# Layer B attention: the probabilities of the first four latent heads are turned by vector block transposes and DMAs instead of TensorE transposes

A Trainium2 kernel in Tile, reviewed for correctness before it was run.

## The reference

~~~python
import jax, jax.numpy as jnp
from jax import lax
import numpy as np
D_MODEL = 2048
BATCH = 1
SEQ = 256
DEPTH = 2
N_A = DEPTH // 2
N_B = DEPTH - N_A
MIX_W = D_MODEL
MEM_HEADS = 4
MEM_HEAD_DIM = 128
MEM_W = MEM_HEADS * MEM_HEAD_DIM
CHUNK = 128
G_HEADS = 12
G_DIM = 128
G_W = G_HEADS * G_DIM
MLA_HEADS = 12
NOPE_DIM = 128
ROPE_DIM = 64
V_DIM = 128
Q_RANK = 512
KV_RANK = 512
Q_BLOCK = 128
ROPE_THETA = 10000.0
D_FF = 5632
CONV_W = 3
EPS = 1e-6
kernel_name = "yoco_gmlp_mla_memxattn_convffn"
def rmsnorm(x, g):
    x32 = x.astype(jnp.float32)
    y = x32 * lax.rsqrt(jnp.mean(x32 * x32, axis=-1, keepdims=True) + EPS)
    return (y * g.astype(jnp.float32)).astype(x.dtype)
def rope_tables(positions, dtype):
    inv = 1.0 / (ROPE_THETA ** (jnp.arange(0, ROPE_DIM, 2, dtype=jnp.float32) / ROPE_DIM))
    ang = positions.astype(jnp.float32)[..., None] * inv
    return jnp.cos(ang).astype(dtype), jnp.sin(ang).astype(dtype)
def apply_rope(x, cos, sin):
    x1, x2 = jnp.split(x, 2, axis=-1)
    return jnp.concatenate([x1 * cos - x2 * sin, x2 * cos + x1 * sin], axis=-1)
def spatial_gating(z_u, z_v, g_v, w_sp, b_sp):
    B, S, _ = z_u.shape
    u = jax.nn.gelu(z_u, approximate=False)
    v = rmsnorm(jax.nn.gelu(z_v, approximate=False), g_v)
    vb = v.reshape(B, S // CHUNK, CHUNK, G_HEADS, G_DIM)
    w = w_sp * jnp.tril(jnp.ones((CHUNK, CHUNK), w_sp.dtype))
    sv = jnp.einsum('gts,bnsgc->bntgc', w, vb) + b_sp.T[None, None, :, :, None]
    return u * sv.reshape(B, S, G_W)
def mla_attention(q_lat, g_q_lat, w_uq, w_uk, w_uv, c_kv, k_rope, cos, sin):
    B, S, _ = q_lat.shape
    q = (rmsnorm(q_lat, g_q_lat) @ w_uq).reshape(B, S, MLA_HEADS, NOPE_DIM + ROPE_DIM)
    q_nope = q[..., :NOPE_DIM]
    q_rope = apply_rope(q[..., NOPE_DIM:], cos[:, :, None, :], sin[:, :, None, :])
    n_blk = S // Q_BLOCK
    scale = (NOPE_DIM + ROPE_DIM) ** -0.5
    k_pos = jnp.arange(S)
    def to_blocks(t):
        return jnp.moveaxis(t.reshape(B, n_blk, Q_BLOCK, *t.shape[2:]), 1, 0)
    def block(args):
        qn, qr, i = args
        qa = jnp.einsum('bqhn,rhn->bqhr', qn, w_uk)
        s = (jnp.einsum('bqhr,bkr->bhqk', qa, c_kv)
             + jnp.einsum('bqhp,bkp->bhqk', qr, k_rope)).astype(jnp.float32) * scale
        q_pos = i * Q_BLOCK + jnp.arange(Q_BLOCK)
        s = jnp.where(k_pos[None, :] <= q_pos[:, None], s, -jnp.inf)
        p = jax.nn.softmax(s, axis=-1).astype(c_kv.dtype)
        o_lat = jnp.einsum('bhqk,bkr->bqhr', p, c_kv)
        return jnp.einsum('bqhr,rhv->bqhv', o_lat, w_uv)
    o = lax.map(block, (to_blocks(q_nope), to_blocks(q_rope), jnp.arange(n_blk)))
    return jnp.moveaxis(o, 0, 1).reshape(B, S, MLA_HEADS * V_DIM)
def memory_attention(q_m, mem, g_mem, w_mem_kv):
    B, S, _ = q_m.shape
    M = mem.shape[1]
    q = q_m.reshape(B, S, MEM_HEADS, MEM_HEAD_DIM)
    kv = rmsnorm(mem, g_mem) @ w_mem_kv
    k = kv[..., :MEM_W].reshape(B, M, MEM_HEADS, MEM_HEAD_DIM)
    v = kv[..., MEM_W:].reshape(B, M, MEM_HEADS, MEM_HEAD_DIM)
    s = jnp.einsum('bshd,bmhd->bhsm', q, k).astype(jnp.float32) * (MEM_HEAD_DIM ** -0.5)
    p = jax.nn.softmax(s, axis=-1).astype(v.dtype)
    return jnp.einsum('bhsm,bmhd->bshd', p, v).reshape(B, S, MEM_W)
def conv_ffn(h, w_up, cw, cb, w_down):
    S = h.shape[1]
    a = h @ w_up
    ap = jnp.pad(a, ((0, 0), (CONV_W - 1, 0), (0, 0)))
    c = sum(ap[:, k:k + S] * cw[k] for k in range(CONV_W)) + cb
    gate, val = c[..., :D_FF], c[..., D_FF:]
    return (jax.nn.silu(gate) * val) @ w_down
def setup_inputs(seed: int = 0) -> dict:
    key = jax.random.key(seed)
    ks = jax.random.split(key, 26)
    def nrm(k, shape, scale):
        return jax.random.normal(k, shape, jnp.float32) * scale
    def gain(k, shape):
        return 1.0 + 0.05 * jax.random.normal(k, shape, jnp.float32)
    D = D_MODEL
    return {
        "x": nrm(ks[0], (BATCH, SEQ, D), 1.0),
        "mem": nrm(ks[1], (BATCH, 256, D), 1.0),
        "positions": (jnp.arange(SEQ, dtype=jnp.int32)[None, :]
                      + jax.random.randint(ks[2], (BATCH, 1), 0, 1024, dtype=jnp.int32)),
        "g_mix": gain(ks[3], (DEPTH, D)),
        "g_ffn": gain(ks[4], (DEPTH, D)),
        "g_final": gain(ks[5], (D,)),
        "w_in_a": nrm(ks[6], (N_A, D, 2 * G_W + MEM_W), D ** -0.5),
        "g_v": gain(ks[7], (N_A, G_W)),
        "w_sp": nrm(ks[8], (N_A, G_HEADS, CHUNK, CHUNK), CHUNK ** -0.5),
        "b_sp": 1.0 + 0.1 * jax.random.normal(ks[9], (N_A, G_HEADS, CHUNK), jnp.float32),
        "g_kv": gain(ks[10], (D,)),
        "w_kv_a": nrm(ks[11], (D, KV_RANK + ROPE_DIM), D ** -0.5),
        "g_kv_lat": gain(ks[12], (KV_RANK,)),
        "w_in_b": nrm(ks[13], (N_B, D, Q_RANK + MEM_W), D ** -0.5),
        "g_q_lat": gain(ks[14], (N_B, Q_RANK)),
        "w_uq": nrm(ks[15], (N_B, Q_RANK, MLA_HEADS * (NOPE_DIM + ROPE_DIM)), Q_RANK ** -0.5),
        "w_uk": nrm(ks[16], (N_B, KV_RANK, MLA_HEADS, NOPE_DIM), KV_RANK ** -0.5),
        "w_uv": nrm(ks[17], (N_B, KV_RANK, MLA_HEADS, V_DIM), KV_RANK ** -0.5),
        "g_mem": gain(ks[18], (DEPTH, D)),
        "w_mem_kv": nrm(ks[19], (DEPTH, D, 2 * MEM_W), D ** -0.5),
        "w_out": nrm(ks[20], (DEPTH, MIX_W, D), MIX_W ** -0.5),
        "w_ffn_up": nrm(ks[21], (DEPTH, D, 2 * D_FF), D ** -0.5),
        "conv_w": nrm(ks[22], (DEPTH, CONV_W, 2 * D_FF), CONV_W ** -0.5),
        "conv_b": nrm(ks[23], (DEPTH, 2 * D_FF), 0.01),
        "w_ffn_down": nrm(ks[24], (DEPTH, D_FF, D), D_FF ** -0.5),
    }
def reference(x, mem, positions, g_mix, g_ffn, g_final, w_in_a, g_v, w_sp, b_sp,
              g_kv, w_kv_a, g_kv_lat, w_in_b, g_q_lat, w_uq, w_uk, w_uv,
              g_mem, w_mem_kv, w_out, w_ffn_up, conv_w, conv_b, w_ffn_down):
    cos, sin = rope_tables(positions, x.dtype)
    c_kv = None
    k_rope = None
    for l in range(DEPTH):
        if l == N_A:
            kv = rmsnorm(x, g_kv) @ w_kv_a
            c_kv = rmsnorm(kv[..., :KV_RANK], g_kv_lat)
            k_rope = apply_rope(kv[..., KV_RANK:], cos, sin)
        h = rmsnorm(x, g_mix[l])
        if l < N_A:
            z = h @ w_in_a[l]
            main = spatial_gating(z[..., :G_W], z[..., G_W:2 * G_W], g_v[l], w_sp[l], b_sp[l])
            q_m = z[..., 2 * G_W:]
        else:
            j = l - N_A
            z = h @ w_in_b[j]
            main = mla_attention(z[..., :Q_RANK], g_q_lat[j], w_uq[j], w_uk[j], w_uv[j],
                                 c_kv, k_rope, cos, sin)
            q_m = z[..., Q_RANK:]
        mo = memory_attention(q_m, mem, g_mem[l], w_mem_kv[l])
        x = x + jnp.concatenate([main, mo], axis=-1) @ w_out[l]
        x = x + conv_ffn(rmsnorm(x, g_ffn[l]), w_ffn_up[l], conv_w[l], conv_b[l], w_ffn_down[l])
    return rmsnorm(x, g_final)
_drawn_inputs = setup_inputs
def setup_inputs(seed=0):
    import zlib
    import numpy as np
    out = dict(_drawn_inputs(seed))
    spreads = {}
    factors = {'g_v': 3.061,
     'g_kv': 5.241,
     'g_kv_lat': 5.228,
     'g_q_lat': 8.0,
     'g_mem': 8.0,
     'conv_b': 6.249}
    for name, (base, spread) in spreads.items():
        noise = np.random.default_rng([zlib.crc32(name.encode()), seed]).standard_normal(out[name].shape)
        drawn = base * np.exp(spread * noise) if base else spread * noise
        out[name] = __import__('jax').numpy.asarray(drawn.astype(out[name].dtype))
    for name, factor in factors.items():
        out[name] = (out[name] * factor).astype(out[name].dtype)
    return out
~~~

## The kernel before

This version passed the check below.

Parts that the change does not touch are left out, as marked.

~~~python
import math
from contextlib import ExitStack, nullcontext
import concourse.bass as bass
import concourse.tile as tile
from concourse import mybir
from concourse.masks import make_identity
F32 = mybir.dt.float32
F32R = mybir.dt.float32r
I32 = mybir.dt.int32
BF16 = mybir.dt.bfloat16
AF = mybir.ActivationFunctionType
ALU = mybir.AluOpType
AX = mybir.AxisListType
P = 128
D = 2048
S = 256
NB = D // P
GH = 12
GW = GH * 128
MH = 4
MW = 512
FF = 5632
FB = FF // P
QR = 512
KR = 512
ROPE = 64
HALF = ROPE // 2
THETA = 10000.0
EPS = 1e-6
FF_GROUPS = (4, 4, 3)
PLACE = 19
WARM = 10
def exact_pieces(value, bits, count):
# ... lines 34 to 42 left out
    return pieces
def two_pi_pieces(scale, bits, count):
    from fractions import Fraction
    digits = Fraction(
# ... lines 47 to 61 left out
class Pending(list):
    def some(self):
        for f in self.pop(0) if self else ():
            f()
    def ask(self, steps, counts):
        for n in counts:
            self.append(steps[:n])
            steps = steps[n:]
        assert not steps
class Turn:
    def __init__(self, nc, p, small, n):
        self.nc, self.p, self.n = nc, p, n
        self.small = small.rearrange("p (b n c) -> p b n c", b=4, c=32)
    def squares(self, first, count):
        src = self.p[:, first * P : (first + count) * P].rearrange("p (n b c) -> p n b c", n=count, b=4)
        self.nc.vector.transpose(self.small[:, :, first : first + count, :].rearrange("p b n c -> p n b c"), src)
    def place(self, q, b):
        lanes = lambda i: slice(32 * i, 32 * i + 32)
        out = self.p[lanes(b)].rearrange("p (n q c) -> p n q c", n=self.n, q=4)[:, :, q, :]
        self.nc.sync.dma_start(out=out, in_=self.small[lanes(q), b])
    def places(self):
        return [lambda q=q, b=b: self.place(q, b) for q in range(4) for b in range(4)]
class Kernel:
    def __init__(self, ctx, tc, t, out):
# ... lines 86 to 89 left out
        pool = lambda name, bufs=1, **k: ctx.enter_context(tc.tile_pool(name=name, bufs=bufs, **k))
# ... lines 91 to 97 left out
    def psum(self, dt=F32):
        return self.ps.tile([P, 512], dt, tag="ps", name=self.uid("ps"))
    def tmp(self, pool, shape, tag, bufs=2, dt=F32):
        return pool.tile(shape, dt, tag=tag, name=self.uid(tag), bufs=bufs)
    def chunk(self, src, nk, ncol, gains=None, twice=False, place=PLACE):
        nc, n = self.nc, nk * ncol
        raw = self.wp.tile([P, 1024], F32, tag="raw", name=self.uid("raw"), bufs=4)
        hi = self.wp.tile([P, 1088], F32R, tag="whi", name=self.uid("whi"), bufs=4)
        lo = self.wp.tile([P, 1088], F32R, tag="wlo", name=self.uid("wlo"), bufs=4)
# ... lines 107 to 126 left out
    def both_halves(self, src, gain):
        nc = self.nc
        raw = self.wp.tile([P, 1024], F32, tag="raw", name=self.uid("raw"), bufs=4)
        hi = self.wp.tile([P, 1088], F32R, tag="whi", name=self.uid("whi"), bufs=4)
        lo = self.wp.tile([P, 1088], F32R, tag="wlo", name=self.uid("wlo"), bufs=4)
# ... lines 132 to 143 left out
    def mm_fm(self, jobs):
# ... lines 145 to 148 left out
        for acc, wh, wl, x, first, last in jobs:
            mm(acc, wl, x[:, :S], start=False, stop=last)
    def gemm_fm(self, src, kbs, nblk, rhs, evict, nk=2, gain=None, hooks={}):
        banks = [self.psum() for _ in range(nblk // 2)]
        accs = [bank[:, i * S : (i + 1) * S] for bank in banks for i in range(2)]
# ... lines 154 to 177 left out
    def gemm_tm(self, src, nkb, ncol, lhs, evict, nk=2, gain=None, hooks={}, late=0):
# ... lines 179 to 181 left out
        ET = mybir.EngineType
# ... lines 183 to 216 left out
    def scaled(self, out, acc, r):
        self.nc.vector.tensor_tensor(out, acc, r.rearrange("p (o s) -> p o s", o=1).to_broadcast([P, 2, S]), ALU.mult)
    def split(self, hl, x):
        nc = self.nc
        nc.scalar.activation(hl[:, :S], x, AF.Copy)
        nc.vector.tensor_tensor(hl[:, S:], x, hl[:, :S].bitcast(F32), ALU.subtract)
    def split_pair(self, hl, x):
        nc = self.nc
        nc.scalar.activation(hl[:, :, :S], x, AF.Copy)
        nc.vector.tensor_tensor(hl[:, :, S:], x, hl[:, :, :S].bitcast(F32), ALU.subtract)
    def split_gain(self, hl, x, g):
        nc = self.nc
        nc.scalar.activation(hl[:, :S], x, AF.Copy, scale=g)
# ... lines 230 to 255 left out
    def constants(self):
        nc, cp = self.nc, self.cp
        self.ones = cp.tile([P, P], F32, name="ones")
        nc.vector.memset(self.ones, 1.0)
        self.gT = cp.tile([P, NG], F32, name="gT")
# ... lines 261 to 264 left out
        self.cT = cp.tile([P, 2, 4, FB * 2], F32, name="cT")
# ... lines 266 to 268 left out
    def masks(self):
        nc, cp = self.nc, self.cp
        self.ident = cp.tile([P, P], F32, name="ident")
        make_identity(nc, self.ident)
        self.keep = cp.tile([P, P], F32, name="keep")
# ... lines 274 to 278 left out
        self.fold = cp.tile([P, P], F32, name="fold")
        for h in range(2):
            nc.vector.tensor_tensor(self.fold[:, h * ROPE : (h + 1) * ROPE], i2[:, 0, :], i2[:, 1, :], ALU.add)
        self.mask = cp.tile([P, 3 * P], F32, name="mask")
# ... lines 283 to 293 left out
    def rope_angles(self, rt):
        nc, t = self.nc, self.t
        pi = rt.tile([P, 2], I32, name="pos_i")
        nc.sync.dma_start(out=pi, in_=t["positions"])
        pos = rt.tile([P, 2], F32, name="pos")
        nc.vector.tensor_copy(pos, pi)
        inv = rt.tile([P, HALF], F32, name="inv")
        for i, v in enumerate(INV_FREQ):
            nc.gpsimd.memset(inv[:, i : i + 1], v)
        ang = rt.tile([P, 2, HALF], F32, name="ang")
        for a in range(2):
            nc.vector.tensor_scalar(ang[:, a, :], inv, pos[:, a : a + 1], None, ALU.mult)
        k = rt.tile([P, 2, HALF], F32, name="turns")
# ... lines 307 to 313 left out
        cos = rt.tile([P, 2, P], F32, name="cos")
        sin = rt.tile([P, 2, P], F32, name="sin")
        sn = rt.tile([P, 2, HALF], F32, name="sn")
# ... lines 317 to 327 left out
    def rope_tables(self):
        nc, cp = self.nc, self.cp
        self.cosT = cp.tile([P, S], F32, name="cosT")
        self.sinT = cp.tile([P, S], F32, name="sinT")
# ... lines 332 to 336 left out
        nc.vector.tensor_copy(self.sinT, acc[:, S:])
    def squares(self, total, x, h, pool):
        nc = self.nc
        x = x[:, 4 * h : 4 * h + 4, :]
# ... lines 341 to 364 left out
    def start(self):
        nc, t, tc = self.nc, self.t, self.tc
        self.x = self.ap.tile([P, NB, S], F32, name="xT")
        self.xhl = self.ap.tile([P, NB, 512], F32R, tag="xhl", name=self.uid("xhl"))
        mhl = self.ap.tile([P, NB, 512], F32R, tag="big", name=self.uid("memhl"))
        self.kT = [pool.tile([P, MH, S], F32, name=self.uid("kT")) for pool in (self.mk, self.cp)]
        self.mv = [pool.tile([P, 2, MW], F32, name=self.uid("mv")) for pool in (self.mk, self.cp)]
        self.rt = self.cp.tile([P, 2], F32, name="rt0")
        self.rb = self.tmp(self.cp, [P, S], "rbc", 2)
        with tc.tile_pool(name="st", bufs=1) as st:
            self.gp = st
            mT = st.tile([P, NB, S], F32, name="memT")
            mrt = st.tile([P, 2], F32, name="mrt")
            mrb = st.tile([P, S], F32, name="mrb")
            mparts = st.tile([P, 4, S], F32, name="mparts")
            xparts = st.tile([P, 4, S], F32, name="xparts")
# ... lines 381 to 390 left out
            kept = {}
            def ask(name, parts):
                kept[name] = self.both_sums(parts, st)
            def columns(name, rt):
# ... lines 395 to 405 left out
            accs = [bank[:, i * S : (i + 1) * S] for bank in banks[:2] for i in range(2)]
            hooks = {
                3: sums(mT, mparts, 0), 7: sums(mT, mparts, 1), 8: [call(load, 0)], 10: [call(load, 1)],
                11: sums(mT, mparts, 2), 12: [call(load, 2)], 14: [call(load, 3)], 15: sums(mT, mparts, 3) + [call(ask, "m", mparts)],
            }
            pieces = {1: (1, 1), 2: (2, 2), 4: (4, 4), 8: (8, 4), 12: (12, 4)}
            mm = nc.tensor.matmul
            for k in range(NB):
                wload, parts, hi, lo = self.both_halves(self.rows(w[0], 0, 2 * MW)(k, 1), self.gain("g_mem", k))
                if k == 0:
# ... lines 416 to 421 left out
                    parts(0)
                else:
                    if k in pieces:
                        mem(*pieces[k])
                    order = (1, 0) if k == 1 else (slice(0, 2),)
                    for o in order:
                        wload(o)
                    if k == 1:
                        self.split(mhl[:, 1, :], mT[:, 1, :])
                    elif k % 2 == 0:
                        self.split_pair(mhl[:, k : k + 2, :], mT[:, k : k + 2, :])
                    for o in order:
                        parts(o)
                cols = lambda x, b: x[:, 1, b * P : (b + 1) * P]
                self.mm_fm([(accs[b], cols(hi, b), cols(lo, b), m(k), k == 0 and b % 2 == 0, k == NB - 1 and b % 2 == 1) for b in range(4)])
                for tb in range(2):
                    xh, xl = m(k)[:, tb * P : (tb + 1) * P], m(k)[:, S + tb * P : S + (tb + 1) * P]
                    mm(banks[2 + tb], xh, hi[:, 0], start=k == 0, stop=False)
                    mm(banks[2 + tb], xl, hi[:, 0], start=False, stop=False)
                for tb in range(2):
                    mm(banks[2 + tb], m(k)[:, tb * P : (tb + 1) * P], lo[:, 0], start=False, stop=k == NB - 1)
                for f in hooks.get(k, ()):
                    f()
            late = []
            hooks = (
                {
                    0: [self.masks, call(columns, "m", mrt)],
# ... lines 449 to 452 left out
                {
                    0: [lambda: [f() for f in late], call(operand, 5)], 1: [call(operand, 6)] + sums(self.x, xparts, 0), 2: [call(operand, 7)] + sums(self.x, xparts, 1),
                    3: sums(self.x, xparts, 2), 4: sums(self.x, xparts, 3), 5: [call(ask, "x", xparts)],
                    6: [lambda: nc.sync.dma_start(out=self.cT, in_=t["conv"]), call(columns, "x", self.rt)],
                    7: [call(rows, "x", self.rb)],
                },
            )
            g = lambda k: self.gain("g_mem", NB + k)
            self.gemm_fm(self.rows(w[1], MW, MW), list(range(NB)), MH, m, lambda b, acc: late.append(call(ek, 1, b, acc)), gain=g, hooks=hooks[0])
            self.gemm_tm(self.rows(w[1], 0, MW), NB, MW, m, lambda tb, acc: ev(1, tb, acc), gain=g, hooks=hooks[1])
    def memory_scores(self, l, h, q, pool, p):
        nc = self.nc
        acc = self.psum()
        for sb in range(2):
            nc.tensor.matmul(
                acc[:, sb * S : (sb + 1) * S], q[:, sb * P : (sb + 1) * P], self.kT[l][:, h, :], start=True, stop=True
            )
        scale = 128 ** -0.5
        mx = self.tmp(pool, [P, 2], "mx", 4)
        nc.vector.tensor_reduce(mx, acc.rearrange("p (a m) -> p a m", a=2), AX.X, ALU.max)
        nc.vector.tensor_scalar(mx, mx, -scale, None, ALU.mult)
        a4 = acc.rearrange("p (a m c) -> p a m c", a=2, m=2)
        den = self.tmp(pool, [P, 2], "den", 4)
        for sb in range(2):
            nc.scalar.activation(p[:, sb], a4[:, sb], AF.Exp, bias=mx[:, sb : sb + 1], scale=scale, accum_out=den[:, sb : sb + 1])
        nc.vector.reciprocal(den, den)
        for sb in range(2):
            nc.scalar.activation(p[:, sb], p[:, sb], AF.Copy, scale=den[:, sb : sb + 1])
    def memory_out(self, l, h, pT, hl):
        nc, v = self.nc, self.mv[l]
        o = self.psum()
        for mb in range(2):
            nc.tensor.matmul(o[:, :S], v[:, mb, h * P : (h + 1) * P], pT[:, mb * S : (mb + 1) * S], start=mb == 0, stop=mb == 1)
        self.split(hl[:, GH + h, :], o[:, :S])
    def add_residual(self, j, acc):
        x = self.x[:, j : j + 2, :]
        self.nc.vector.tensor_tensor(x, acc, x, ALU.add)
    def new_hl(self):
        self.xhl = self.ap.tile([P, NB, 512], F32R, tag="xhl", name=self.uid("xhl"))
        self.ssum = self.tmp(self.cp, [P, S], "ssum", 2)
    def next_operand(self, j, gain):
        x = self.x[:, j : j + 2, :]
        if gain is None:
            self.split_pair(self.xhl[:, j : j + 2, :], x)
        else:
            for i in range(2):
                self.split_gain(self.xhl[:, j + i, :], x[:, i, :], gain(j + i))
        self.square_add(self.ssum, x, j == 0, self.cp)
    def w_out(self, l, hl, order, hooks={}):
        self.new_hl()
        def group(g):
            def evict(b, acc):
                self.add_residual(4 * g + b, acc)
                self.next_operand(4 * g + b, lambda j: self.gain("g_ffn", l * NB + j))
            self.gemm_fm(self.rows(self.t["w_out"][l], g * 512, 512), order, 4, lambda k: hl[:, k, :], evict, hooks=hooks if g == 0 else {})
        for g in range(4):
            group(g)
    def ffn(self, l, after=None, to_tokens=None, tokens=None):
# ... lines 511 to 515 left out
        with self.tc.tile_pool(name=self.uid("ff"), bufs=1) as fp:
            g0 = 0
            for part, ng in enumerate(FF_GROUPS):
                h = self.ap.tile([P, NB, 512], F32R, tag="big", name=self.uid("h"))
                def conv(b, acc):
# ... lines 521 to 523 left out
                    for i in range(2):
                        w = lambda j: self.cT[:, l, j, b + i : b + i + 1]
                        nc.scalar.activation(c[:, i, :], a[:, i, :], AF.Identity, scale=w(2), bias=w(3))
                        for j in (1, 0):
                            o = c[:, i, 2 - j :]
                            nc.vector.scalar_tensor_tensor(o, a[:, i, : S - 2 + j], w(j), o, ALU.mult, ALU.add)
                    return c
                for g in range(g0, g0 + ng):
# ... lines 532 to 535 left out
                    def ev(b, acc):
# ... lines 537 to 540 left out
                        self.split_pair(h[:, j : j + 2, :], hv)
                    ks = list(range(NB))
                    extra = [to_tokens.get((g, i), {}) if to_tokens is not None else {} for i in range(2)]
                    self.gemm_fm(self.rows(up, g * 512, 512), ks, 4, lambda k: xhl[:, k, :], eg, hooks=first if g == 0 else extra[0])
                    self.gemm_fm(self.rows(up, FF + g * 512, 512), ks, 4, lambda k: xhl[:, k, :], ev, hooks=extra[1])
                last = part == len(FF_GROUPS) - 1
                if last and l == 0:
                    self.new_hl()
                dn = down[g0 * 512 : (g0 + ng) * 512]
                for j in range(4):
                    src = self.rows(dn, j * 512, 512)
                    if tokens is not None:
                        self.gemm_tm(
                            src, 4 * ng, 512, lambda k: h[:, k, :], lambda tb, acc: tokens(j, tb, acc, last), late=3 if last and j == 3 else 0
                        )
                        continue
                    def ed(b, acc):
                        self.add_residual(4 * j + b, acc)
                        if last:
                            after(4 * j + b)
                    self.gemm_fm(src, list(range(4 * ng)), 4, lambda k: h[:, k, :], ed)
                g0 += ng
    def layer_a(self):
        nc, t, tc = self.nc, self.t, self.tc
        w, xhl, rt, rb = t["w_in_a"][0], self.xhl, self.rt, self.rb
        x = lambda k: xhl[:, k, :]
        ks = list(range(NB))
        with ExitStack() as ctx:
            la = ctx.enter_context(tc.tile_pool(name="la", bufs=1))
            vn = la.tile([P, 2, GW], F32, name="vn")
            vs = la.tile([P, 2, 3], F32, name="vs")
            zhooks = ({2: [lambda: self.rope_angles(la)]}, {4: [self.rope_tables]}, {})
            for c in range(3):
                def evz(tb, acc):
                    cols = slice(c * 512, (c + 1) * 512)
                    nc.scalar.activation(vn[:, tb, cols], acc, AF.Gelu, scale=rt[:, tb : tb + 1])
                    nc.scalar.activation(acc, vn[:, tb, cols], AF.Square, accum_out=vs[:, tb, c : c + 1])
                self.gemm_tm(self.rows(w, GW + c * 512, 512), NB, 512, x, evz, hooks=zhooks[c])
            vt = la.tile([P, 2], F32, name="vt")
            vr = la.tile([P, 2], F32, name="vr")
            nc.vector.tensor_reduce(vt, vs, AX.X, ALU.add)
            self.rstd(vr, vt, GW, self.cp, "rt")
            for tb in range(2):
                nc.vector.tensor_scalar(vn[:, tb, :], vn[:, tb, :], vr[:, tb : tb + 1], None, ALU.mult)
            qm = la.tile([P, MH, S], F32, name="qm")
            wT = la.tile([P, GH, P], F32, name="wT")
            bb = la.tile([P, GH, P], F32, name="bb")
            def spatial_weights():
                nc.sync.dma_start(out=bb, in_=t["b_sp"][0].rearrange("(o g) t -> o g t", o=1).to_broadcast([P, GH, P]))
                nc.sync.dma_start(out=wT, in_=t["w_sp"])
                for g in range(0, GH, 4):
                    mask = self.keep.rearrange("p (o t) -> p o t", o=1).to_broadcast([P, 4, P])
                    nc.vector.tensor_tensor(wT[:, g : g + 4, :], wT[:, g : g + 4, :], mask, ALU.mult)
# ... lines 594 to 603 left out
            def eq(b, acc):
                self.scaled(qm[:, b : b + 2, :], acc, rb)
            hooks = {1: [spatial_weights], **{4 + i: [lambda i=i: gates(3 * i)] for i in range(4)}}
            self.gemm_fm(self.rows(w, 2 * GW, MW), ks, MH, x, eq, hooks=hooks)
            hl = self.ap.tile([P, NB, 512], F32R, tag="big", name=self.uid("mainhl"))
            pm, small = (la.tile([P, MH * 512], F32, name=name) for name in ("pm", "small"))
            turned = Turn(nc, pm, small, 4 * MH)
            def scores(h):
                view = pm[:, 512 * h : 512 * (h + 1)].rearrange("p (m a c) -> p a m c", m=2, a=2)
                self.memory_scores(0, h, qm[:, h, :], la, view)
            def out(h):
                self.memory_out(0, h, pm[:, 512 * h : 512 * (h + 1)], hl)
            each = lambda f, *hs: [lambda h=h: f(h) for h in hs]
            mhooks = {2: each(scores, 0, 1), 4: each(scores, 2, 3) + [lambda: turned.squares(0, 8)]}, {0: [lambda: turned.squares(8, 8)]}, {5: each(out, *range(MH))}
            for c in range(3):
                def eu(b, acc):
# ... lines 620 to 625 left out
                    nc.vector.tensor_tensor(u4, u4, v4, ALU.mult)
                    self.split_pair(hl[:, g : g + 2, :], u)
                if c == 1:
                    self.pending.ask(turned.places(), [0] * 6 + [2] * 8)
                with tc.manual_schedule(engines={mybir.EngineType.SP}) if c else nullcontext():
                    self.gemm_fm(self.rows(w, c * 512, 512), ks, 4, x, eu, hooks=mhooks[c])
            self.w_out(0, hl, [12, 13, 14, 15] + list(range(12)))
    def layer_b(self):
        nc, t, tc = self.nc, self.t, self.tc
# ... lines 635 to 638 left out
        gk = lambda k: self.gain("g_kv", k)
        ks = list(range(NB))
        x = lambda k: xhl[:, k, :]
        mm, tt = nc.tensor.matmul, nc.vector.tensor_tensor
        with tc.tile_pool(name="lb", bufs=1) as lb:
            ctx = ExitStack()
            qhl = lb.tile([P, 4, 512], F32R, name="qhl")
            chl = lb.tile([P, 4, 512], F32R, name="chl")
            krs = lb.tile([P, 2, S], F32R, name="krs")
            qm = lb.tile([P, MH, S], F32, name="qm1")
            lt = ctx.enter_context(tc.tile_pool(name="lt", bufs=1))
            def latent(name):
                lat = lt.tile([P, 4, S], F32, name=name)
                sums = lt.tile([P, S], F32, name=name + "s")
# ... lines 653 to 670 left out
            ek, fk = latent("ck")
            self.gemm_fm(self.rows(wkv, 0, KR), ks, 4, x, ek, gain=gk, hooks={3: [lambda: self.rstd_bc(rb, ssum, D)]})
            eq, fq = latent("ql")
            self.gemm_fm(self.rows(w, 0, QR), ks, 4, x, eq, gain=gm, hooks={4: [lambda: fk(chl, KR, "g_kv_lat")]})
            kr = lt.tile([P, S], F32, name="kr")
            acc = self.psum()[:, :S]
# ... lines 677 to 681 left out
            def rotary_key():
                nc.scalar.activation(kr, acc, AF.Copy)
                sums = self.psum()
                mm(sums[:, :S], self.fold, kr, start=True, stop=True)
                tt(kr, sums[:, :S], rb, ALU.mult)
                r = rotate(kr)
                nc.scalar.activation(krs[:, 0, :], r, AF.Copy)
                tt(krs[:, 1, :], r, krs[:, 0, :].bitcast(F32), ALU.subtract)
            def em(b, acc):
                self.scaled(qm[:, b : b + 2, :], acc, rb)
            hooks = {2: [rotary_key], 5: [lambda: fq(qhl, QR, "g_q_lat")]}
            self.gemm_fm(self.rows(w, QR, MW), ks, MH, x, em, gain=gm, hooks=hooks)
            hl = self.ap.tile([P, NB, 512], F32R, tag="big", name=self.uid("mainhl"))
            scratch = self.ap.tile([P, NB * 512], F32, tag="xhl", name="scratch")
            v = scratch[:, : 2 * GW].rearrange("p (a c) -> p a c", a=2)
            wuv = t["w_uv"][0].rearrange("r h v -> r (h v)")
            def values(c):
                def ev(tb, acc):
                    nc.scalar.activation(v[:, tb, c * 512 : (c + 1) * 512], acc, AF.Copy)
                self.gemm_tm(self.rows(wuv, c * 512, 512), 4, 512, lambda k: chl[:, k, :], ev)
            values(0)
            ctx.close()
            lp = ctx.enter_context(tc.tile_pool(name="lp", bufs=1))
            wuq = t["w_uq"][0]
            wuk = t["w_uk"][0].rearrange("r h n -> r (h n)")
            HD = 128 + ROPE
            scale = HD ** -0.5
            qn, qr, kn, pa = {}, {}, {}, {}
            def queries(pr):
                banks = [self.psum() for _ in range(2)]
                accs = [banks[0][:, :S], banks[0][:, S:], banks[1][:, :S]]
                src = self.rows(wuq, pr * 2 * HD, 2 * HD)
                for c in range(0, 4, 2):
                    hi, lo = self.chunk(src(c, 2), 2, 2 * HD)
                    jobs = []
                    for j, a in enumerate(accs):
                        cols = slice(j * P, (j + 1) * P)
                        jobs += [(a, hi[:, i, cols], lo[:, i, cols], qhl[:, c + i, :], c + i == 0 and j != 1, c + i == 3 and j != 0) for i in range(2)]
                    self.mm_fm(jobs)
                qn[pr] = self.tmp(lp, [P, 2, S], "qn", 2)
                nc.scalar.activation(qn[pr], banks[0].rearrange("p (j s) -> p j s", j=2), AF.Copy)
                r = rotate(accs[2])
                qr[pr] = self.tmp(lp, [P, 2, S], "qr", 2, F32R)
                for j in range(2):
                    own, far = (slice(o * ROPE, (o + 1) * ROPE) for o in (j, 1 - j))
                    nc.scalar.activation(qr[pr][own, j, :], r[own, :], AF.Copy)
                    tt(qr[pr][far, j, :], r[own, :], qr[pr][own, j, :].bitcast(F32), ALU.subtract)
            def keys(pr):
                kn[pr] = self.tmp(lp, [P, 2, S], "kn", 2)
                def ev(b, acc):
                    nc.scalar.activation(kn[pr][:, b : b + 2, :], acc, AF.Copy)
                self.gemm_fm(self.rows(wuk, pr * 256, 256), list(range(4)), 2, lambda k: chl[:, k, :], ev, nk=4)
            def scores(h):
                pr, j = divmod(h, 2)
                sc = self.psum()
                part = (slice(0, P), slice(P, 3 * P))
                for qb in range(2):
                    n = P * (qb + 1)
                    o = sc[:, part[qb]]
                    q = slice(qb * P, (qb + 1) * P)
                    mm(o, qn[pr][:, j, q], kn[pr][:, j, :n], start=True, stop=False)
                    for i in range(2):
                        mm(o, qr[pr][:, j, q], krs[:, i, :n], start=False, stop=i == 1)
                mx = self.tmp(lp, [P, 2], "mx", 4)
                den = self.tmp(lp, [P, 2], "den", 4)
                p = self.tmp(lp, [P, 3 * P], "p", 3)
                for qb in range(2):
                    nc.vector.tensor_tensor_reduce(
                        p[:, part[qb]], sc[:, part[qb]], self.mask[:, part[qb]], 1.0, -3e38, ALU.add, ALU.max, mx[:, qb : qb + 1]
                    )
                nc.vector.tensor_scalar(mx, mx, -scale, None, ALU.mult)
                for qb in range(2):
                    nc.scalar.activation(
                        p[:, part[qb]], p[:, part[qb]], AF.Exp, bias=mx[:, qb : qb + 1], scale=scale, accum_out=den[:, qb : qb + 1]
                    )
                nc.vector.reciprocal(den, den)
                for qb in range(2):
                    nc.vector.tensor_scalar(p[:, part[qb]], p[:, part[qb]], den[:, qb : qb + 1], None, ALU.mult)
                pa[h] = p
            def turn(h):
                p = pa.pop(h)
                acc = self.psum()
                for i in range(3):
                    nc.tensor.transpose(acc[:, i * P : (i + 1) * P], p[:, i * P : (i + 1) * P], self.ident)
                pT = self.tmp(lp, [P, 512], "pT", 3)
                nc.scalar.activation(pT[:, : 3 * P], acc[:, : 3 * P], AF.Copy)
                pa[h] = pT
            def attend(h):
                pT = pa.pop(h)
                o = self.psum()
                cols = slice(h * P, (h + 1) * P)
                mm(o[:, :S], v[:, 0, cols], pT[:, :S], start=True, stop=False)
                mm(o[:, P:S], v[:, 1, cols], pT[:, S : S + P], start=False, stop=True)
                self.split(hl[:, h, :], o[:, :S])
            pm = scratch[:, 2 * GW : 2 * GW + MH * 512]
            memory = Turn(nc, pm, lp.tile([P, MH * 512], F32, name="small"), 4 * MH)
            def mscores(h):
                self.memory_scores(1, h, qm[:, h, :], lp, pm[:, 512 * h : 512 * (h + 1)].rearrange("p (m a c) -> p a m c", m=2, a=2))
            def mout(h):
                self.memory_out(1, h, pm[:, 512 * h : 512 * (h + 1)], hl)
            each = lambda f, *hs: [lambda h=h: f(h) for h in hs]
            run = lambda fs: [f() for f in fs]
            with tc.manual_schedule(engines={mybir.EngineType.SP}):
                for i in range(GH // 2):
                    if i == 3:
                        self.pending.ask(memory.places(), [2] * 8)
                    queries(i)
                    keys(i)
                    if i == 0:
                        run(each(mscores, *range(MH)))
                    if i == 1:
                        run([lambda k=k: memory.squares(8 * k, 8) for k in range(2)])
                    if i >= 2:
                        run(each(turn, 2 * i - 4, 2 * i - 3))
                    if i in (2, 4):
                        values(i // 2)
                    if i >= 1:
                        run(each(scores, 2 * i - 2, 2 * i - 1))
                    if i >= 2:
                        run(each(attend, 2 * i - 4, 2 * i - 3))
                run(each(mout, *range(MH)) + each(scores, 10, 11) + each(turn, 8, 9))
                hooks = {0: each(attend, 8, 9) + each(turn, 10, 11), 2: each(attend, 10, 11)}
                self.w_out(1, hl, [12, 13, 14, 15] + list(range(12)), hooks)
            ctx.close()
    def run(self):
        nc, tc, t = self.nc, self.tc, self.t
        self.constants()
        with tc.tile_pool(name="mk", bufs=1) as self.mk:
            ET = mybir.EngineType
            with tc.manual_schedule(engines={ET.PE, ET.Activation, ET.DVE, ET.SP}):
                self.start()
            self.layer_a()
        self.ffn(0, lambda j: self.next_operand(j, None))
        self.layer_b()
        with tc.tile_pool(name="fin", bufs=1) as fin:
            xt = fin.tile([P, 2, D], F32, name="xt")
            sums = fin.tile([P, 2, 5], F32, name="fsums")
            r = fin.tile([P, 2], F32, name="froot")
            half = fin.tile([P, 1], F32, name="fexp")
            nc.gpsimd.memset(half, -0.5)
            slot = lambda: self.tmp(fin, [P, NB * S], "slot", 1)
            small = slot().rearrange("p (b a j c) -> p b a j c", b=4, a=2, j=NB)
            gb = []
            def gains():
                gb.append(slot()[:, :D])
                nc.sync.dma_start(out=gb[0], in_=t["g_final"].rearrange("(o d) -> o d", o=1).to_broadcast([P, D]))
            def turn(j, a):
                src = self.x[:, j : j + 8, a * P : (a + 1) * P].rearrange("p j (b c) -> p j b c", b=4)
                dst = small[:, :, a, j : j + 8, :].rearrange("p b j c -> p j b c")
                tc.keep_in_program_order(nc.vector.transpose(dst, src))
            def place(q, b):
                lanes = lambda i: slice(32 * i, 32 * i + 32)
                out = xt[lanes(b)].rearrange("p a d -> p (a d)").rearrange("p (j q c) -> p j q c", j=2 * NB, q=4)[:, :, q, :]
                tc.keep_in_program_order(nc.sync.dma_start(out=out, in_=small[lanes(q), b].rearrange("p a j c -> p (a j) c")))
            one = lambda x, tb: x[:, tb : tb + 1]
            def add(tb, c, acc, n, last, scaled=True):
                o = xt[:, tb, c]
                nc.vector.tensor_tensor(o, acc, o, ALU.add)
                if not last:
                    return
                junk = self.tmp(fin, [P, 512], "fjunk", 2)[:, : c.stop - c.start]
                nc.vector.tensor_tensor_reduce(
                    junk, o, o, 1.0 / D, EPS if n == 0 else sums[:, tb, n - 1 : n], ALU.mult, ALU.add, sums[:, tb, n : n + 1]
                )
                if scaled:
                    nc.vector.tensor_tensor(o, o, gb[0][:, c], ALU.mult)
            def root(tb, n):
                nc.gpsimd.tensor_tensor(one(r, tb), sums[:, tb, n : n + 1], half, ALU.pow)
            def both(tb, c):
                y = xt[:, tb, c]
                nc.vector.scalar_tensor_tensor(y, y, one(r, tb), gb[0][:, c], ALU.mult, ALU.mult)
            def scale(tb, c):
                y = xt[:, tb, c]
                nc.vector.tensor_scalar(y, y, one(r, tb), None, ALU.mult)
            def scale_act(tb, c):
                y = xt[:, tb, c]
                nc.scalar.activation(y, y, AF.Copy, scale=one(r, tb))
            def store(engine, tb, c):
                engine.dma_start(out=self.out[0, tb * P : (tb + 1) * P, c], in_=xt[:, tb, c])
            def tokens(j, part, acc, last):
                c0 = j * 512
                if not (last and j == 3):
                    add(part, slice(c0, c0 + 512), acc, j, last)
                elif part == 0:
                    add(0, slice(1536, 2048), acc, 3, True, False)
                    root(0, 3)
                    both(0, slice(1536, 2048))
                    scale(0, slice(1024, 1536))
                    scale_act(0, slice(0, 1024))
                    store(nc.sync, 0, slice(1024, 2048))
                    store(nc.sync, 0, slice(0, 1024))
                elif part == 1:
                    add(1, slice(1536, 1792), acc[:, :S], 3, True)
                else:
                    add(1, slice(1792, 2048), acc[:, :S], 4, True, False)
                    root(1, 4)
                    scale(1, slice(1024, 1536))
                    store(nc.sync, 1, slice(1024, 1536))
                    scale_act(1, slice(0, 512))
                    store(nc.sync, 1, slice(0, 512))
                    both(1, slice(1792, 2048))
                    scale(1, slice(1536, 1792))
                    store(nc.sync, 1, slice(1536, 2048))
                    scale_act(1, slice(512, 1024))
                    store(nc.scalar, 1, slice(512, 1024))
            call = lambda f, *a: lambda: f(*a)
            turns = {(0, 1): {2 * i: [call(turn, 8 * (i // 2), i % 2)] for i in range(4)}, (3, 1): {7: [gains]}}
            for i in range(16):
                n = 3 + i
                turns.setdefault((1 + n // 8, n // 4 % 2), {})[2 * (n % 4) + 1] = [call(place, i // 4, i % 4)]
            self.ffn(1, to_tokens=turns, tokens=tokens)
INV_FREQ = [float(1.0 / (THETA ** (2.0 * i / ROPE))) for i in range(HALF)]
GAINS = (("g_mem", 32), ("g_mix", 32), ("g_ffn", 32), ("g_kv", 16), ("g_v", 12), ("g_kv_lat", 4), ("g_q_lat", 4))
NG = sum(n for _, n in GAINS)
_INS = ["g_final", "w_in_a", "b_sp", "w_kv_a", "w_in_b", "w_uq", "w_uk", "w_uv", "w_mem_kv", "w_out", "w_ffn_up", "w_ffn_down"]
def laid_out(inputs):
# ... lines 898 to 905 left out
    out["gains"] = np.concatenate([blocks(a[name]) for name, _ in GAINS], axis=1)
    conv = np.concatenate([a["conv_w"], a["conv_b"][:, None, :]], axis=1)
    out["conv"] = conv.reshape(2, 4, 2 * FB, P).transpose(3, 0, 1, 2)
    out["w_sp"] = a["w_sp"][0].transpose(2, 0, 1)
    rope = np.r_[0:16, 32:48, 16:32, 48:64]
    out["w_kv_a"] = np.concatenate([a["w_kv_a"][:, :KR], a["w_kv_a"][:, KR:][:, rope]], axis=1)
    pairs = a["w_uq"][0].reshape(QR, GH // 2, 2, 128 + ROPE)
    parts = [pairs[:, :, :, :128].reshape(QR, GH // 2, 256), pairs[:, :, :, 128:][:, :, :, rope].reshape(QR, GH // 2, 2 * ROPE)]
    out["w_uq"] = np.concatenate(parts, axis=2).reshape(1, QR, -1)
    return {name: np.ascontiguousarray(v) for name, v in out.items()}
def kernel(**inputs):
# ... lines 917 to 920 left out
    for name, a in laid_out(inputs).items():
        arrays[f"in_{name}"] = a
        t[name] = nc.dram_tensor(f"in_{name}", a.shape, mybir.dt.from_np(a.dtype), kind="ExternalInput").ap()
    out = nc.dram_tensor("out_y", (1, S, D), F32, kind="ExternalOutput").ap()
    with tile.TileContext(nc, schedule_with_timeline_sim=True) as tc, ExitStack() as ctx:
        Kernel(ctx, tc, t, out).run()
    r = run_bass_kernel_spmd(nc, [arrays], core_ids=[0])
    return r.results[0]["out_y"]
~~~

## The change

The change takes the transposes of heads 0 to 3 off TensorE and out of PSUM. Their softmax probabilities go into an unused part of `scratch`, where a second `Turn` object transposes 32x32 squares on VectorE and puts the squares in place with sixteen small DMAs spread over the weight loads. The normalisation of these heads moves to ScalarE. Their `attend` steps move into the output projection, whose block order is changed so that heads 0 to 3 are consumed last.

~~~diff
--- before.py
+++ after.py
@@ -743,9 +743,10 @@
                     for i in range(2):
                         mm(o, qr[pr][:, j, q], krs[:, i, :n], start=False, stop=i == 1)
                 mx = self.tmp(lp, [P, 2], "mx", 4)
                 den = self.tmp(lp, [P, 2], "den", 4)
-                p = self.tmp(lp, [P, 3 * P], "p", 3)
+                early = h < EARLY
+                p = room[:, 3 * P * h : 3 * P * (h + 1)] if early else self.tmp(lp, [P, 3 * P], "p", 3)
                 for qb in range(2):
                     nc.vector.tensor_tensor_reduce(
                         p[:, part[qb]], sc[:, part[qb]], self.mask[:, part[qb]], 1.0, -3e38, ALU.add, ALU.max, mx[:, qb : qb + 1]
                     )
@@ -755,9 +756,12 @@
                         p[:, part[qb]], p[:, part[qb]], AF.Exp, bias=mx[:, qb : qb + 1], scale=scale, accum_out=den[:, qb : qb + 1]
                     )
                 nc.vector.reciprocal(den, den)
                 for qb in range(2):
-                    nc.vector.tensor_scalar(p[:, part[qb]], p[:, part[qb]], den[:, qb : qb + 1], None, ALU.mult)
+                    if early:
+                        nc.scalar.activation(p[:, part[qb]], p[:, part[qb]], AF.Copy, scale=den[:, qb : qb + 1])
+                    else:
+                        nc.vector.tensor_scalar(p[:, part[qb]], p[:, part[qb]], den[:, qb : qb + 1], None, ALU.mult)
                 pa[h] = p
             def turn(h):
                 p = pa.pop(h)
                 acc = self.psum()
@@ -774,8 +778,12 @@
                 mm(o[:, P:S], v[:, 1, cols], pT[:, S : S + P], start=False, stop=True)
                 self.split(hl[:, h, :], o[:, :S])
             pm = scratch[:, 2 * GW : 2 * GW + MH * 512]
             memory = Turn(nc, pm, lp.tile([P, MH * 512], F32, name="small"), 4 * MH)
+            EARLY = 4
+            n = 3 * P * EARLY
+            room, small = (scratch[:, o : o + n] for o in (2 * GW + MH * 512, 2 * GW + MH * 512 + n))
+            latents = Turn(nc, room, small, 3 * EARLY)
             def mscores(h):
                 self.memory_scores(1, h, qm[:, h, :], lp, pm[:, 512 * h : 512 * (h + 1)].rearrange("p (m a c) -> p a m c", m=2, a=2))
             def mout(h):
                 self.memory_out(1, h, pm[:, 512 * h : 512 * (h + 1)], hl)
@@ -784,25 +792,31 @@
             with tc.manual_schedule(engines={mybir.EngineType.SP}):
                 for i in range(GH // 2):
                     if i == 3:
                         self.pending.ask(memory.places(), [2] * 8)
+                    if i == 5:
+                        self.pending.ask(latents.places(), [2] * 8)
                     queries(i)
                     keys(i)
                     if i == 0:
                         run(each(mscores, *range(MH)))
                     if i == 1:
                         run([lambda k=k: memory.squares(8 * k, 8) for k in range(2)])
-                    if i >= 2:
+                    if i == 3:
+                        run([lambda k=k: latents.squares(6 * k, 6) for k in range(2)])
+                    early = 2 * i - 4 < EARLY
+                    if i >= 2 and not early:
                         run(each(turn, 2 * i - 4, 2 * i - 3))
                     if i in (2, 4):
                         values(i // 2)
                     if i >= 1:
                         run(each(scores, 2 * i - 2, 2 * i - 1))
-                    if i >= 2:
+                    if i >= 2 and not early:
                         run(each(attend, 2 * i - 4, 2 * i - 3))
                 run(each(mout, *range(MH)) + each(scores, 10, 11) + each(turn, 8, 9))
-                hooks = {0: each(attend, 8, 9) + each(turn, 10, 11), 2: each(attend, 10, 11)}
-                self.w_out(1, hl, [12, 13, 14, 15] + list(range(12)), hooks)
+                hooks = {0: each(attend, 8, 9) + each(turn, 10, 11), 2: each(attend, 10, 11, *range(EARLY))}
+                order = [12, 13, 14, 15] + list(range(EARLY, GH)) + list(range(EARLY))
+                self.w_out(1, hl, order, hooks)
             ctx.close()
     def run(self):
         nc, tc, t = self.nc, self.tc, self.t
         self.constants()
~~~

## The check

The check is the build for the chip, then a run in the instruction-level simulator with its race detector on. The run must end, and the outputs must be finite and agree with the reference within bounds. The ways it can end:

A. it passes
B. a data race: two accesses to the same memory (SBUF, PSUM or DRAM) that nothing orders, a PSUM bank conflict among them
C. a semaphore race: a wait that different increments can meet, or an increment or clear that is not ordered with a wait and can change what the wait sees
D. deadlock or hang: instructions wait on each other for ever, whether the build finds the cycle, the simulator stops, or the run times out
E. NaN or inf turns up in an output or on the way
F. wrong values: finite, but they differ from the reference by more than the check allows
G. a read of memory that was never written or still holds another tile's data, or an access out of bounds
H. the build refuses the kernel: no space, an operand or instruction that the hardware rules do not allow, or a check of the builder such as low-precision accumulation
I. the chip stops the program with an error

## The review, before the run

**Space.** `scratch` has 8192 columns. `v` takes 0–3071, `pm` 3072–5119, `room` 5120–6655 and the new `small` 6656–8191. The views are disjoint and end exactly at the tile's edge.

**Layout.** `scores` fills 384 columns per head: (q0,k0), (q1,k0), (q1,k1). Four heads give 12 blocks of 128, which matches `Turn(nc, room, small, 3 * EARLY)`. The calls `squares(0,6)` and `squares(6,6)` cover all 12.
- VectorE transposes only 32x32 blocks (the Trainium skill, "VectorE: DVE Perf Modes"), so `place(q, b)` must move the squares.
- It gives `room[32b+i, n, 32q+c] = p[32q+c, n, 32b+i]`, a correct 128x128 transpose once all 16 places are done. `attend` then finds the layout that `turn` used to produce.

**Uninitialised reads.** Both `part` slices of each early head are written before `squares` reads them at `i == 3`; heads 2 and 3 are scored at `i == 2`. Safe.

**Ring slots.** Early heads leave the `"p"` ring, and heads 4–11 use it in the same rhythm as before. `pT` (3 buffers) never holds more than two waiting heads. Hook 2 now asks for six PSUM tiles in turn, each released by `split`. Safe.

**Reuse of `scratch`.** `new_hl` takes the `"xhl"` tag again, but its first write is in group 0's evict, after every traced access to `scratch`. Safe.

**Normalisation.** `AF.Copy` with `scale=den[...]` is the form `memory_scores` already uses. Safe.

**Projection order.** The chunks are (12,13), (14,15), (4,5), (6,7), (8,9), (10,11), (0,1), (2,3). Each `hl` block is written before its chunk. Safe.

**Places against `attend`: the least trusted point.** Tile derives dependencies from the order in which code is traced. A matmul traced before a DMA write gets the older bytes, and the DMA then waits for that matmul. All 16 places must therefore be traced before `attend(0..3)`.

The places are queued by `self.pending.ask(latents.places(), [2] * 8)` at `i == 5`, which makes eight groups of two. The call to `some()` is in omitted lines, so its rate has to be inferred.
- Layer A queues `[0] * 6 + [2] * 8`, 14 groups, before the `c == 1` GEMM. It reads the result at hook 5 of `c == 2`. One pop per chunk gives 8 + 6 = 14, an exact fit if a hook follows its own chunk.
- The memory places, queued at `i == 3`, get 3 chunks there (two in `queries`, one in `keys`). They get 5 at `i == 4`, including two from `values(2)`. That is again exactly 8.
- One pop per GEMM would give only 7 before `mout`, and the earlier version passed.

At one pop per chunk, the new queue gets 3 pops at `i == 5`. `w_out` chunks 0, 1 and 2 add 3 more. Hook 2, `each(attend, 10, 11, *range(EARLY))`, therefore runs after 6 of 8 groups, or 12 of 16 places.

`places()` runs `q` outermost, so the four missing places are all of `q == 3`. Columns 96–127 of every block of `room` still hold untransposed probabilities when the matmuls read them. Queries 96–127 and 224–255 of heads 0–3 get wrong sums. The last places land at chunks 3 and 4, too late. Hook 4 would be the first legal one; hook 5 also precedes chunk 6.

The stale columns are finite and written, and the late DMAs are ordered behind the matmuls. The symptom would be neither NaN nor a race. A quarter of the queries in 4 of the 16 blocks entering `w_out` is a large error.

**Deadlock.** The late places sit in SP order behind matmuls that need only earlier loads. No cycle found.

**Remaining doubt.** Two pops per chunk, or loads traced two chunks ahead, would finish the places before hook 2. The exact fits argue against both.

Chances: A 25%, B 4%, C 1%, D 3%, E 1%, F 61%, G 2%, H 3%, I 0%.

Forecast: F

## The result

The version gave wrong values.

~~~text
output 0 (1, 256, 2048): relative error 1.597e-01 (under 2e-2 is asked for); farthest at (0, 102, 1090): -2.2346768379211426 for 0.3204866349697113
~~~

## The repair

A later version passed the same check. Against the failing version:

~~~diff
--- before.py
+++ after.py
@@ -785,43 +785,41 @@
             latents = Turn(nc, room, small, 3 * EARLY)
             def mscores(h):
                 self.memory_scores(1, h, qm[:, h, :], lp, pm[:, 512 * h : 512 * (h + 1)].rearrange("p (m a c) -> p a m c", m=2, a=2))
             def mout(h):
                 self.memory_out(1, h, pm[:, 512 * h : 512 * (h + 1)], hl)
             each = lambda f, *hs: [lambda h=h: f(h) for h in hs]
             run = lambda fs: [f() for f in fs]
             with tc.manual_schedule(engines={mybir.EngineType.SP}):
                 for i in range(GH // 2):
-                    if i == 3:
-                        self.pending.ask(memory.places(), [2] * 8)
                     if i == 5:
-                        self.pending.ask(latents.places(), [2] * 8)
+                        self.pending.ask(latents.places(), [5, 5, 6])
                     queries(i)
                     keys(i)
-                    if i == 0:
-                        run(each(mscores, *range(MH)))
-                    if i == 1:
-                        run([lambda k=k: memory.squares(8 * k, 8) for k in range(2)])
-                    if i == 3:
-                        run([lambda k=k: latents.squares(6 * k, 6) for k in range(2)])
                     early = 2 * i - 4 < EARLY
                     if i >= 2 and not early:
                         run(each(turn, 2 * i - 4, 2 * i - 3))
                     if i in (2, 4):
                         values(i // 2)
                     if i >= 1:
                         run(each(scores, 2 * i - 2, 2 * i - 1))
                     if i >= 2 and not early:
                         run(each(attend, 2 * i - 4, 2 * i - 3))
-                run(each(mout, *range(MH)) + each(scores, 10, 11) + each(turn, 8, 9))
-                hooks = {0: each(attend, 8, 9) + each(turn, 10, 11), 2: each(attend, 10, 11, *range(EARLY))}
-                order = [12, 13, 14, 15] + list(range(EARLY, GH)) + list(range(EARLY))
-                self.w_out(1, hl, order, hooks)
+                    if i == 3:
+                        run([lambda k=k: latents.squares(6 * k, 6) for k in range(2)])
+                    if i < MH:
+                        mscores(i)
+                    if i in (2, 4):
+                        memory.squares(4 * i - 8, 8)
+                run(each(scores, 10, 11) + each(attend, *range(EARLY)) + each(turn, 8, 9))
+                self.pending.ask(memory.places(), [2, 2, 3, 3, 3, 3])
+                hooks = {0: each(attend, 8, 9) + each(turn, 10, 11), 2: each(attend, 10, 11), 4: each(mout, *range(MH))}
+                self.w_out(1, hl, list(range(NB)), hooks)
             ctx.close()
     def run(self):
         nc, tc, t = self.nc, self.tc, self.t
         self.constants()
         with tc.tile_pool(name="mk", bufs=1) as self.mk:
             ET = mybir.EngineType
             with tc.manual_schedule(engines={ET.PE, ET.Activation, ET.DVE, ET.SP}):
                 self.start()
             self.layer_a()
~~~

## Which parts matter

Each of these was run through the same check:

- only the part of the repair at lines 794 to 805 (from `if i == 3:`) of the failing version: read memory that it had not written, or went out of bounds ("RuntimeError: Attempt to read data for sbuf tensor scratch_13393 (id: 1484) accessed memory that's potentially conflicting with /   - xhl_1376_11652 (line 491, ")
- only the part of the repair at lines 815 to 818 (from `run(each(mout, *range(MH)) + each(scores, 10, 11) + each(turn, 8, 9))`) of the failing version: gave wrong values ("output 0 (1, 256, 2048): relative error 4.313e-01 (under 2e-2 is asked for); farthest at (0, 222, 851): 0.9093292951583862 for -1.9207854270935059")

## Why

**The fault.** The early heads are read before their transposes are complete. `self.pending.ask(latents.places(), [2] * 8)` at `i == 5` queues sixteen DMAs as eight groups of two. A group is emitted only when `some()` is called. `{..., 2: each(attend, 10, 11, *range(EARLY))}` then traces `attend(0..3)` at hook 2 of `w_out`.

Tile orders accesses as they are traced. The matmuls of `attend` are traced before the remaining places, so they read the older bytes of `room`, and those DMAs wait behind them. Every access is ordered and every byte was written, so the result is finite wrong values.

**The count.** The `some()` calls are in omitted lines, so the rate is inferred from the runs.
- The repair passes with `[5, 5, 6]` and `attend(0..3)` straight after the loop. `queries(5)` (two chunks) and `keys(5)` (one chunk) must therefore emit at least three groups.
- The repair also passes with six groups, `[2, 2, 3, 3, 3, 3]`, needed by hook 4 of `w_out`. At one group per chunk this means that chunk 5 is loaded before hook 4 runs, so at hooks 2 and 4 loads likely run one chunk ahead.
- Hook 2 then sees four groups from `w_out`. Three plus four is seven of eight, or 14 of 16 places.

`places()` runs `q` outermost, so the last group is (q=3, b=2) and (q=3, b=3). On partitions 64–127, columns 96–127 of every block still hold untransposed probabilities. Queries 96–127 and 224–255 of heads 0–3 are wrong. The farthest error, at row 102, lies in that range.

**The part runs.** Lines 815–818 alone move `attend(0..3)` up to the end of the loop but keep `[2] * 8`. They also move `mout` to hook 4, change the block order and queue `memory.places()` a second time, so the run does not test the move by itself. At three groups emitted, only six places are done: all of q=0 and two of q=1. The error rises from 1.597e-01 to 4.313e-01. The farthest row, 222, is query 94 of its block. That row belongs to q=2, which is now also missing, as the explanation predicts.

Lines 794–805 alone bring in `[5, 5, 6]` but delete every call of `mscores`, `memory.squares` and `latents.squares`; the replacement calls are a separate insertion. The places then read `small`, and `mout` reads `pm`, both parts of `scratch` that nothing wrote and that still held the earlier `xhl` tile. That run says nothing about the regrouping. It does not show which of the two reads came first.

**What the repair does.** `[5, 5, 6]` is the cure: all sixteen places are traced within trip 5, before any `attend(0..3)`. It restores the order and does not merely silence the check. With it, and with no memory places queued ahead of it, `attend(0..3)` can stand at the end of the loop, as the passing run shows; in the second part run, which has that move without the regrouping, the error is larger.

The rest reschedules the memory heads and is not needed for this fault: `mscores(i)` one per trip, `memory.squares` at `i in (2, 4)`, the later `latents.squares`, `memory.places()` queued before `w_out`, `mout` at hook 4 and the order `list(range(NB))`.

The smallest repair that the evidence supports is to change only `[2] * 8` to `[5, 5, 6]` in the failing version (not run). Moving `attend(0..3)` from hook 2 to hook 4 should also serve if `values(2)` emits its two groups, since blocks 0–3 are consumed only in the last two chunks (not run); if it emits none, the count at hook 4 is one group short.

**Not settled.** The exact number of missing places is open. If `values(2)` emits nothing, memory groups would be left over at `i == 5` and fewer latent places would be done. That at least one group came late fits the failing run, the second part run and the passing repair.

## On a chip

It would do the same harm on a chip: the matmuls are ordered ahead of the last place DMAs, so heads 0–3 would give finite wrong results for those queries without any error. This rests on the order of the calls in the code; no chip run is shown.

## The review in hindsight

The review was right in letter, cause and affected rows. The deciding step was to require that "All 16 places must therefore be traced before `attend(0..3)`" and then to count groups against the hook. It named queries 96–127 and 224–255, and the farthest error fell at row 102.

Its number, "after 6 of 8 groups, or 12 of 16 places", is probably one group short. The rate is in omitted lines, and the passing repair points to loads one chunk ahead at hook 2, so 14 of 16.

One argument was weaker than stated. "That is again exactly 8" was used as an exact fit against faster emission. In the version before, `mout` ran after trip 5, whose three further chunks left room for 11 groups. That slack could be seen in the loop, so the memory places did not fix the rate as tightly as claimed. The conclusion survived, because one chunk of lookahead still leaves a group late.

## What to carry to other kernels

When work is dripped out a few steps at a time from a queue, count the emissions up to the place where the consumer is traced, not up to where its result is used. Tile will order a consumer traced too early before the remaining writes, and neither the race detector nor the unwritten-memory check objects if the old bytes are finite and belong to the same tile. When a consumer is moved earlier, shorten the drip with it: in the part run that moved the reader up and kept the old grouping, among other changes, the error was 4.313e-01 against 1.597e-01.
